# A change to a kernel

A Trainium2 kernel in Tile. Each change is traced through the code before it is run; then its result is given, and at the end why.

## The inputs

From the reference program:

~~~python
D_MODEL = 1024
BATCH = 1
SEQ = 512
DEPTH = 1
D_POOL = D_MODEL
POOL_GROUPS = 4
POOL_GROUP_DIM = D_POOL // POOL_GROUPS
POOL_WINDOWS = (2, 4, 8, 16)
D_MLSTM = D_MODEL
MLSTM_HEADS = 4
HEAD_DIM = D_MLSTM // MLSTM_HEADS
N_DIRS = 2
CONV_WIDTH = 5
CHUNK = 128
N_BRANCHES = 2
EPS = 1e-6
NEG_INIT = -1e30
SPLIT_SIZES = (D_POOL, D_POOL, D_MLSTM, D_MLSTM, D_MLSTM, D_MLSTM, D_MLSTM,
               2 * N_DIRS * MLSTM_HEADS, D_MODEL, D_MODEL)
D_IN = 2 * D_POOL + 5 * D_MLSTM + 2 * N_DIRS * MLSTM_HEADS + N_BRANCHES * D_MODEL
DEPTH_2 = 2
HEAD_DIM_2 = 64
A_Q_HEADS = 6
A_KV_HEADS = 2
WINDOW = 128
B_HEADS = 6
MOBA_BLOCK = 256
MOBA_TOPK = 3
MOBA_Q_CHUNK = 64
C_HEADS = 12
FOX_Q_BLOCK = 128
MEM_HEADS = 4
MEM_LEN = 256
EVEN_MIX = (A_Q_HEADS + B_HEADS + MEM_HEADS) * HEAD_DIM_2
ODD_MIX = (C_HEADS + MEM_HEADS) * HEAD_DIM_2
EVEN_IN = sum(EVEN_SPLIT)
ODD_IN = sum(ODD_SPLIT)
N_ALIBI = A_Q_HEADS + B_HEADS
NEG = -1e30
SCALE = HEAD_DIM_2 ** -0.5
def setup_inputs(seed=0):
    out = dict(first_inputs(seed))
    for name, value in second_inputs(seed + 1).items():
        if name != "x":
            out[name + "_2"] = value
    return out
def setup_inputs(seed=0):
    import zlib
    import numpy as np
    out = dict(_drawn_inputs(seed))
    spreads = {}
    factors = {'conv_qk_b': 8.0,
     'b_igate': 8.0,
     'e_norm_2': 8.0,
     'e_qk_norm_2': 8.0,
     'e_sinks_2': 5.937,
     'e_mem_norm_2': 8.0,
     'o_norm_2': 8.0,
     'o_qk_norm_2': 8.0,
     'o_mem_norm_2': 8.0}
    for name, (base, spread) in spreads.items():
        noise = np.random.default_rng([zlib.crc32(name.encode()), seed]).standard_normal(out[name].shape)
        drawn = base * np.exp(spread * noise) if base else spread * noise
        out[name] = __import__('jax').numpy.asarray(drawn.astype(out[name].dtype))
    for name, factor in factors.items():
        out[name] = (out[name] * factor).astype(out[name].dtype)
    return out
~~~

## The kernel

This version passes the check below. Parts that the changes do not touch are left out, as marked.

~~~python
from collections import deque
from contextlib import ExitStack
import concourse.bass as bass
import concourse.tile as tile
from concourse import mybir
F32 = mybir.dt.float32
F32R = mybir.dt.float32r
BF16 = mybir.dt.bfloat16
I32 = mybir.dt.int32
AF = mybir.ActivationFunctionType
OP = mybir.AluOpType
AX = mybir.AxisListType
T = 512
NT = 4
DM = 1024
KD = 8
WMAX = 272
EPS = 1e-6
BIG = 1e30
POOL_WINDOWS = (2, 4, 8, 16)
LO, HI = slice(0, 64), slice(64, 128)
def bcast_rows(ap, offset, dims):
    return bass.AP(tensor=ap.tensor, offset=ap.offset + offset, ap=[[0, 128]] + dims)
def blk(j):
    return slice(j * 128, j * 128 + 128)
def pack(sizes):
    where, used = {}, []
    for k, n in sorted(sizes.items(), key=lambda e: -e[1]):
        b = next((b for b, u in enumerate(used) if u + n <= 512), None)
        if b is None:
            b = len(used)
            used.append(0)
        where[k] = (b, used[b])
        used[b] += n
    return where, used
class Net:
    def __init__(self, tc, a, out, stop=None):
        self.tc, self.nc, self.a, self.out, self.stop = tc, tc.nc, a, out, stop
        self.active, self.waiting = [], deque()
        self.splits = iter(())
    def weight_list(self):
        a = self.a
        L = []
        def add(label, *pieces):
            L.append((label, pieces))
        w = a["w_in"][0]
        col = lambda m, c, n=256: m[:, c:c + n]
        add("v0", col(w, 4096), col(w, 7168, 16))
        for h in range(4):
            add(f"q{h}", col(w, 2048 + 256 * h))
            add(f"o{h}", col(w, 5120 + 256 * h))
            add(f"k{h}", col(w, 3072 + 256 * h))
            add(f"z{h}", col(w, 6144 + 256 * h))
            if h:
                add(f"v{h}", col(w, 4096 + 256 * h))
        mix = a["pool_mix_w"][0].rearrange("g c d -> (g c) d")
        u = lambda g: add(f"u{g}", col(w, 256 * g))
        za = lambda g: add(f"za{g}", col(w, 1024 + 256 * g))
        za(0), za(1), u(0), u(1)
        gb = lambda c: add(f"gb{c}", col(w, 8208 + 256 * c))
        pb = lambda c: add(f"pb{c}", col(a["w_proj_mlstm"][0], 256 * c))
        gb(0)
        add("m01", mix[0:512])
        za(2), u(2), za(3), u(3), pb(0)
        add("m23", mix[512:1024])
        for c in range(4):
            if c:
                gb(c), pb(c)
            add(f"ga{c}", col(w, 7184 + 256 * c))
            add(f"pa{c}", col(a["w_proj_pool"][0], 256 * c))
        outs = lambda m: [add(f"out{c}", col(m, 256 * c)) for c in range(4)]
        outs(a["w_out"][0])
        def mem(m):
            add("mk", col(m, 0))
            add("mv", col(m, 256))
        mem(a["e_w_mem_kv_2"][0])
        w = a["e_w_in_2"][0]
        for label, c in (("cm", 1792), ("c0", 0), ("c1", 256), ("c2", 512), ("z0", 2048), ("z1", 2304),
                         ("c4", 1024), ("c5", 1280), ("c3", 768), ("c6", 1536), ("zm", 2816), ("z2", 2560)):
            add(label, col(w, c))
        outs(a["e_w_out_2"][0])
        mem(a["o_w_mem_kv_2"][0])
        w = a["o_w_in_2"][0]
        qk = lambda p: add(f"qk{p}", col(w, 128 * p, 128), col(w, 768 + 128 * p, 128))
        z = lambda label, c: add(label, col(w, 2572 + 256 * c))
        cv = lambda c: add(f"cv{c}", col(w, 1536 + 256 * c))
        add("cm", col(w, 2304, 268))
        cv(0), qk(0), z("z0", 0), qk(1), cv(1), qk(2), z("z1", 1), qk(3), cv(2), qk(4), qk(5)
        z("zm", 3), z("z2", 2)
        outs(a["o_w_out_2"][0])
        self.wlist = L
        self.halves = [(i, h) for i, (_, p) in enumerate(L) for h in range(p[0].shape[0] // 512)]
        self.w32 = {}
        self.dma_i = self.w_i = 0
        self.split_i = -1
    def w_dma(self):
        if self.dma_i == len(self.halves):
            return
        i, h = self.halves[self.dma_i]
        self.dma_i += 1
        t = self.wp.tile([128, 4, WMAX], F32, name="w32", bufs=3)
        c = 0
        for ap in self.wlist[i][1]:
            n = ap.shape[1]
            self.nc.sync.dma_start(t[:, :, c:c + n], ap[h * 512:(h + 1) * 512].rearrange("(k p) c -> p k c", p=128))
            c += n
        self.w32[i, h] = t
    def w_split(self, i, pool=(0, 0, 0, 0)):
        nc = self.nc
        pieces = self.wlist[i][1]
        n = sum(p.shape[1] for p in pieces)
        wh = self.wp.tile([128, KD, WMAX], F32R, name="wh", bufs=2)
        wl = self.wp.tile([128, KD, WMAX], F32R, name="wl", bufs=2)
        self.wt = wh, wl
        for h in range(pieces[0].shape[0] // 512):
            if (i, h) not in self.w32:
                self.w_dma()
            t = self.w32.pop((i, h))
            for q in range(2):
                src = t[:, 2 * q:2 * q + 2, :n]
                s = slice(4 * h + 2 * q, 4 * h + 2 * q + 2)
                nc.scalar.copy(wh[:, s, :n], src)
                (nc.gpsimd if pool[2 * h + q] else nc.vector).tensor_sub(wl[:, s, :n], src, wh[:, s, :n].bitcast(F32))
                if q:
                    self.w_dma()
                yield
    def w(self, label):
        i = self.w_i
        assert self.wlist[i][0] == label, (self.wlist[i][0], label)
        if self.split_i != i:
            self.splits = self.w_split(i)
        for _ in self.splits:
            pass
        r = self.wt
        self.w_i = i + 1
        if i + 1 < len(self.wlist):
            self.split_i = i + 1
            self.splits = self.w_split(i + 1, (0, 1, 0, 1) if self.wlist[i + 1][0] in ("mk", "mv") else (0,) * 4)
        return r
    def tick(self):
        next(self.splits, None)
        if self.waiting and len(self.active) < 3 and (not self.active or self.active[-1][1] >= 4):
            self.active.append([self.waiting.popleft(), 0])
        for ch in list(self.active):
            ch[1] += 1
            try:
                next(ch[0])
            except StopIteration:
                self.active.remove(ch)
    def drain(self):
        while self.active or self.waiting:
            self.tick()
    def chain(self, g):
        self.waiting.append(g)
    def psum(self, tag):
        tag, bufs = ("mm", 3) if tag == "mm" else ("att", 5)
        return self.pp.tile([128, 512], F32, name=tag, tag=tag, bufs=bufs)
    def units_ct(self, w, x, nk=KD, k0=0):
        wh, wl = w
        xh, xl = x
        mm = self.nc.tensor.matmul
        for c in range(2):
            ps = self.psum("mm")
            for k in range(nk):
                if k == nk // 2:
                    self.tick()
                a, b = wh[:, k0 + k, blk(c)], wl[:, k0 + k, blk(c)]
                mm(ps, a, xh[:, k, :], start=(k == 0), stop=False)
                mm(ps, a, xl[:, k, :], start=False, stop=False)
                mm(ps, b, xh[:, k, :], start=False, stop=(k == nk - 1))
            yield c, ps
            self.tick()
    def mm_tc(self, ps, w, x, t, n=256, order=range(KD), first=True, last=True):
        wh, wl = w
        xh, xl = x
        mm = self.nc.tensor.matmul
        for i, k in enumerate(order):
            end = last and i == len(order) - 1
            mm(ps, xh[:, k, blk(t)], wh[:, k, :n], start=(first and i == 0), stop=False, skip_group_check=True)
            mm(ps, xh[:, k, blk(t)], wl[:, k, :n], start=False, stop=False, skip_group_check=True)
            mm(ps, xl[:, k, blk(t)], wh[:, k, :n], start=False, stop=end, skip_group_check=True)
    def units_tc(self, w, x, nt=NT, order=range(KD), before={}, tag="mm"):
        for tp in range(nt // 2):
            ps = self.psum(tag).rearrange("p (a b) -> p a b", a=2)
            for tt in range(2):
                t = 2 * tp + tt
                if t in before:
                    before[t]()
                self.mm_tc(ps[:, tt, :], w, x, t, order=order)
                if not tt:
                    self.tick()
            yield tp, ps
            self.tick()
    def units_t(self, w, x, n=256, order=range(KD), before={}):
        for t in range(NT):
            if t in before:
                before[t]()
            ps = self.psum("att")[:, :n]
            self.mm_tc(ps, w, x, t, n=n, order=order)
            yield t, ps
            self.tick()
    def split(self, h, l, src):
        self.nc.scalar.copy(h, src)
        self.nc.vector.tensor_sub(l, src, h.bitcast(F32))
    def rstd(self, pool, ss, n, cols, name):
        r = pool.tile([128, cols], F32, name=name, bufs=3)
        g = self.nc.gpsimd
        g.tensor_scalar(r, ss, 1.0 / n, EPS, op0=OP.mult, op1=OP.add)
        g.tensor_tensor(r, r, self.mhalf[:, :cols], op=OP.pow)
        return r
    def load_g(self, pool, ap, bufs=1):
        g = pool.tile([128, DM], F32, name="gb", bufs=bufs)
        self.nc.sync.dma_start(g, bcast_rows(ap, 0, [[1, DM]]))
        return g
    def norm_a(self, pool, src, gb):
        nc = self.nc
        ss = pool.tile([128, 1], F32, name="ss", bufs=2)
        self.sumsq(pool, src, ss)
        r = self.rstd(pool, ss, DM, 1, "xr")
        xn = pool.tile([128, DM], F32, name="xn", bufs=2)
        nc.vector.scalar_tensor_tensor(xn, src, r, gb, op0=OP.mult, op1=OP.mult)
        return xn
    def norm_b(self, xn, x, t):
        nc = self.nc
        xh, xl = x
        for hf in range(2):
            ps = self.psum("tp").rearrange("p (a b) -> p a b", a=4)
            for k in range(4):
                nc.tensor.transpose(ps[:, k, :], xn[:, blk(4 * hf + k)], self.ident)
            d = (slice(None), slice(4 * hf, 4 * hf + 4), blk(t))
            self.split(xh[d], xl[d], ps)
    def sumsq(self, pool, src, acc):
        junk = pool.tile([128, 1024], F32, name="junk", bufs=1)
        self.nc.scalar.activation(junk[:, :src.shape[-1]], src, AF.Square, accum_out=acc)
    def consts(self):
        nc, cp = self.nc, self.cp
        self.ident = ident = cp.tile([128, 128], F32, name="ident")
        nc.vector.memset(ident, 1.0)
# ... lines 239 to 242 left out
        self.mhalf = cp.tile([128, 8], F32, name="mhalf")
        nc.vector.memset(self.mhalf, -0.5)
        self.ones = cp.tile([1, 128], F32, name="ones")
        nc.vector.memset(self.ones, 1.0)
        self.identb = cp.tile([128, 128], BF16, name="identb")
        nc.vector.tensor_copy(self.identb, ident)
        self.maskb = cp.tile([128, 128], BF16, name="maskb")
        nc.vector.memset(self.maskb, 0.0)
        nc.gpsimd.affine_select(out=self.maskb, in_=self.maskb, pattern=[[-1, 128]], compare_op=OP.is_ge,
                                fill=BIG, base=0, channel_multiplier=1)
    def param_cols(self, rp):
        nc, a, cp = self.nc, self.a, self.cp
        r1 = rp.tile([128, 128], F32, name="r1")
# ... lines 256 to 260 left out
        r2 = rp.tile([16, 128], F32, name="r2")
# ... lines 262 to 266 left out
        ps = self.psum("tp")
        nc.tensor.transpose(ps[:, 0:128], r1, self.ident)
        nc.tensor.transpose(ps[:, 128:144], r2, self.ident[:16, :16])
        c1 = cp.tile([128, 144], F32, name="c1")
        nc.vector.tensor_copy(c1, ps[:, :144])
        c2 = cp.tile([128, 48], F32, name="c2")
# ... lines 273 to 283 left out
    def layer1(self):
        tc, nc, a = self.tc, self.nc, self.a
        right, st = ExitStack(), ExitStack()
        pool = lambda s, name, **kw: s.enter_context(tc.tile_pool(name=name, bufs=1, reuse_waits="tile", **kw))
        big = lambda p, n: (p.tile([128, KD, T], F32R, name=n + "h"), p.tile([128, KD, T], F32R, name=n + "l"))
        x = big(pool(right, "x1T", side="right"), "x")
        with tc.tile_pool(name="zz", bufs=1, reuse_waits="tile") as zp:
            hp = pool(st, "heads")
            self.vt = (hp.tile([128, NT, 258], F32R, name="vh"), hp.tile([128, NT, 258], F32R, name="vl"))
# ... lines 293 to 295 left out
            self.qpad = [hp.tile([128, T + 4], F32, name=f"qpad{c}") for c in range(2)]
# ... lines 297 to 299 left out
            with tc.tile_pool(name="pre", bufs=1, reuse_waits="tile", side="right") as pre, tc.manual_schedule():
# ... lines 301 to 309 left out
            with tc.tile_pool(name="pool", bufs=1, reuse_waits="tile") as pl:
# ... lines 311 to 326 left out
    def start1(self, pre, hp, x):
        nc, a = self.nc, self.a
        xt = [pre.tile([128, DM], F32, name=f"xt{t}") for t in range(NT)]
        load = lambda t: nc.sync.dma_start(xt[t], a["x"][0, blk(t), :])
        grow = pre.tile([1, DM], F32, name="grow")
        nc.sync.dma_start(grow, a["norm_pre_g"])
# ... lines 333 to 341 left out
        gc = hp.tile([128, NT, 128], F32, name="gcol")
        nc.gpsimd.memset(gc, 0.0)
        self.gwide = [hp.tile([128, 640], F32, name=n, tag=n)[:, :T] for n in ("pH0", "pH1", "pH2", "pH3", "pL0")]
# ... lines 345 to 348 left out
        for hf in range(2):
            nc.tensor.matmul(gps[hf], self.ones, grow[:, 512 * hf:512 * hf + 512], start=True, stop=True)
        ss = pre.tile([128, NT, 2], F32, name="ss")
        junk = pre.tile([128, DM], F32, name="junk")
        half = lambda hf: slice(512 * hf, 512 * hf + 512)
        xn, pt, ps = {}, {}, {}
        def square(t):
            if t == 0:
                nc.scalar.activation(junk[:, half(0)], xt[t][:, half(0)], AF.Square, accum_out=ss[:, t, 0:1])
                nc.vector.tensor_tensor_reduce(out=junk[:, half(1)], in0=xt[t][:, half(1)], in1=xt[t][:, half(1)],
                                               op0=OP.mult, op1=OP.add, scale=1.0, scalar=0.0,
                                               accum_out=ss[:, t, 1:2])
                nc.gpsimd.tensor_tensor(ss[:, t, 0:1], ss[:, t, 0:1], ss[:, t, 1:2], op=OP.add)
            else:
                nc.scalar.activation(junk, xt[t], AF.Square, accum_out=ss[:, t, 0:1])
        def norm(t):
            r = self.rstd(pre, ss[:, t, 0:1], DM, 1, "xr")
            xn[t] = pre.tile([128, DM], F32, name="xn", bufs=2)
            for hf in range(2):
                nc.vector.scalar_tensor_tensor(xn[t][:, half(hf)], xt[t][:, half(hf)], r, gps[hf],
                                               op0=OP.mult, op1=OP.mult)
        def turn(t):
            for hf in range(2):
                pt[t, hf] = self.psum("tp").rearrange("p (a b) -> p a b", a=4)
                for k in range(4):
                    nc.tensor.transpose(pt[t, hf][:, k, :], xn[t][:, blk(4 * hf + k)], self.ident)
        def xsplit(t, hf):
            d = (slice(None), slice(4 * hf, 4 * hf + 4), blk(t))
            self.split(x[0][d], x[1][d], pt[t, hf])
        def mm(t, k0, k1):
            if not k0:
                ps[t] = self.psum("mm")[:, :272]
            self.mm_tc(ps[t], w, x, t, n=272, order=range(k0, k1), first=not k0, last=k1 == KD)
        def evac(t):
            p = ps[t]
            self.split(self.vt[0][:, t, :256], self.vt[1][:, t, :256], p[:, :256])
            nc.vector.tensor_copy(gc[:, t, :].rearrange("p (k d h) -> p k d h", k=2, d=2)[:, :, :, 0:4],
                                  p[:, 256:272].rearrange("p (d k h) -> p k d h", d=2, k=2))
        square(0)
        norm(0)
        turn(0)
        self.split_i, self.splits = 0, self.w_split(0, (0, 0, 0, 1))
        next(self.splits)
        square(1)
        xsplit(0, 0)
        next(self.splits)
        xsplit(0, 1)
        w = self.wt
        norm(1)
        mm(0, 0, 4)
        turn(1)
        next(self.splits)
        next(self.splits)
        assert self.w("v0") is w
        mm(0, 4, 8)
        square(2)
        for hf in range(2):
            xsplit(1, hf)
        norm(2)
        for t in range(1, NT):
            mm(t, 0, 2)
            evac(t - 1)
            self.tick()
            if t + 1 < NT:
# ... lines 413 to 417 left out
                if t + 2 < NT:
                    norm(t + 2)
            else:
                self.chain(prm)
            mm(t, 2, 8)
        evac(NT - 1)
        self.tick()
        self.chain(self.gates(hp, gc))
    def gates(self, hp, gc):
        nc, a = self.nc, self.a
        gbias = hp.tile([128, 1], F32, name="gbias")
# ... lines 429 to 433 left out
        ps = self.psum("tp")
        for t in range(NT):
            nc.tensor.transpose(ps[:, blk(t)], gc[:, t, :], self.ident)
        g, e, ls, F, M = self.gwide
        nc.vector.tensor_scalar_add(g, ps, gbias)
# ... lines 439 to 442 left out
        nc.vector.scalar_tensor_tensor(ls[LO], f, 0.0, e[HI], op0=OP.min, op1=OP.subtract)
        fw, bw = slice(0, 4), slice(32, 36)
        rev = lambda t: t[bw, ::-1]
        nc.vector.tensor_tensor_scan(F[fw], e[fw], ls[fw], 0.0, op0=OP.mult, op1=OP.add)
# ... lines 447 to 457 left out
        ps = self.psum("tp").rearrange("p (a b c) -> p a b c", a=2, b=4)
        for t in range(NT):
            nc.tensor.transpose(ps[:, 0, t, :], g[LO, blk(t)], self.ident[:64, :64])
            nc.tensor.transpose(ps[:, 1, t, :], F[LO, blk(t)], self.ident[:64, :64])
        cc = hp.tile([128, 2, 4, 64], F32, name="ccol")
        nc.vector.tensor_copy(cc, ps)
        self.ccol = lambda i, d, h: cc[:, 0, i, 32 * d + h:32 * d + h + 1]
        self.encol = lambda i, d, h: cc[:, 1, i, 32 * d + h:32 * d + h + 1]
    def conv_silu(self, hp, ps, ch, dst, c):
        nc = self.nc
        qp = self.qpad[c]
        nc.scalar.copy(qp[:, 2:T + 2], ps)
        acc = hp.tile([128, T], F32, name="acc", bufs=2)
        nc.scalar.activation(acc, ps, AF.Identity, scale=self.conv_w(2, ch), bias=self.conv_b(ch))
        for j in (0, 1, 3, 4):
            nc.vector.scalar_tensor_tensor(acc, qp[:, j:j + T], self.conv_w(j, ch), acc, op0=OP.mult, op1=OP.add)
        th = qp[:, 2:T + 2]
        nc.scalar.activation(th, acc, AF.Tanh, scale=0.5)
        nc.vector.scalar_tensor_tensor(acc, th, 1.0, acc, op0=OP.add, op1=OP.mult)
        self.split(dst[0][:, c, :], dst[1][:, c, :], acc)
    def head_units(self, hp, h, x, yb):
        nc = self.nc
        pair = lambda n: (hp.tile([128, 2, T], F32R, name=n + "h"), hp.tile([128, 2, T], F32R, name=n + "l"))
        q, k = pair("q"), pair("k")
        for c, ps in self.units_ct(self.w(f"q{h}"), x):
            self.conv_silu(hp, ps, 2 * h + c, q, c)
        G = hp.tile([128, NT, 256], F32, name="G", bufs=2)
        for tp, ps in self.units_tc(self.w(f"o{h}"), x):
            nc.scalar.activation(G[:, 2 * tp:2 * tp + 2, :], ps, AF.Tanh, scale=0.5)
        for c, ps in self.units_ct(self.w(f"k{h}"), x):
            self.conv_silu(hp, ps, 8 + 2 * h + c, k, c)
        for tp, ps in self.units_tc(self.w(f"z{h}"), x):
            s = slice(2 * tp, 2 * tp + 2)
            tz = hp.tile([128, 2, 256], F32, name="tz", bufs=1)
            nc.scalar.activation(tz, ps, AF.Tanh, scale=0.5)
# ... lines 493 to 495 left out
        if h:
            for tp, ps in self.units_tc(self.w(f"v{h}"), x):
                s = slice(2 * tp, 2 * tp + 2)
                self.split(self.vt[0][:, s, :256], self.vt[1][:, s, :256], ps)
    def mlstm(self, hp, h, q, k, G, yb):
        nc = self.nc
        mm = nc.tensor.matmul
        vh, vl = self.vt
        mb = hp.tile([128, 2, T], F32, name="mb", bufs=1)
        nc.sync.dma_start(mb, bcast_rows(self.mscr, h * T, [[32 * T, 2], [1, T]]))
        pH, pL = [], []
        for i in range(NT):
            ps = self.psum("att")
            for kt in range(2):
                mm(ps, k[0][:, kt, blk(i)], q[0][:, kt, :], start=(kt == 0), stop=False)
                mm(ps, k[0][:, kt, blk(i)], q[1][:, kt, :], start=False, stop=False)
                mm(ps, k[1][:, kt, blk(i)], q[0][:, kt, :], start=False, stop=(kt == 1))
            nf, nb = T - 128 * i, 128 * (i + 1)
            dd = hp.tile([128, 640], F32, name="dd", bufs=2)
# ... lines 515 to 522 left out
            h_ = hp.tile([128, 640], F32R, name=f"pH{i}")
            l_ = hp.tile([128, 640], F32R, name=f"pL{i}")
# ... lines 525 to 530 left out
        for j in range(NT):
            po = []
            for d in range(2):
                p = self.psum("att")
                ii = range(j + 1) if d == 0 else range(j, NT)
                for i in ii:
                    c = 128 * (j - i) if d == 0 else T - 128 * i + 128 * j
                    cs = slice(c, c + 128)
                    mm(p[:, :258], pH[i][:, cs], vh[:, i, :], start=(i == ii[0]), stop=False)
                    mm(p[:, :258], pH[i][:, cs], vl[:, i, :], start=False, stop=False)
                    mm(p[:, :258], pL[i][:, cs], vh[:, i, :], start=False, stop=(i == ii[-1]))
                po.append(p)
            with self.tc.high_priority(offset=150):
                dn = hp.tile([128, 2], F32, name="dn", bufs=2)
# ... lines 545 to 549 left out
                hb = hp.tile([128, 256], F32, name="hb", bufs=4)
# ... lines 551 to 553 left out
                ss = hp.tile([128, 1], F32, name="hss", bufs=2)
                sq = hp.tile([128, 256], F32, name="hsq", bufs=1)
# ... lines 556 to 563 left out
        for j in range(NT):
            for c in range(2):
                nc.tensor.transpose(pt[c][:, blk(j)], hbs[j][:, blk(c)], self.ident)
            if j % 2:
                yield
# ... lines 569 to 573 left out
    def za_units(self, zp, g, x):
        nc = self.nc
        zz = zp.tile([128, 2, T], F32, name="zz", bufs=2)
        for c, ps in self.units_ct(self.w(f"za{g}"), x):
            nc.scalar.activation(zz[:, c, :], ps, AF.Tanh, scale=0.5)
            nc.vector.scalar_tensor_tensor(zz[:, c, :], zz[:, c, :], 1.0, ps, op0=OP.add, op1=OP.mult)
        return zz
    def u_units(self, pl, g, x):
        nc = self.nc
        w = POOL_WINDOWS[g]
        r = (pl.tile([128, 2, T], F32R, name="plh", bufs=2), pl.tile([128, 2, T], F32R, name="pll", bufs=2))
        for c, ps in self.units_ct(self.w(f"u{g}"), x):
            u = pl.tile([128, 544], F32, name="u", bufs=2)
# ... lines 587 to 589 left out
            s = pl.tile([128, 544], F32, name="s1", bufs=2)
            nc.vector.tensor_add(s[:, 1:544], u[:, 0:543], u[:, 1:544])
            lo, hi, step = 1, 544, 1
            while 2 * step < w:
                n = pl.tile([128, 544], F32, name="s2", bufs=2)
# ... lines 595 to 602 left out
    def mix_units(self, w, g, pooled, zz, ya):
        nc = self.nc
        for c, ps in self.units_ct(w, pooled, nk=2, k0=2 * (g % 2)):
            z, ct = zz[:, c, :], 2 * g + c
            nc.vector.scalar_tensor_tensor(z, ps, self.pool_s(ct), z, op0=OP.mult, op1=OP.mult)
            self.split(ya[0][:, ct, :], ya[1][:, ct, :], z)
    def pool_path(self, pl, zp, mp, zz, x, ya, yb):
        nc = self.nc
        self.edge = edge = pl.tile([128, 4, 16], F32, name="edge")
# ... lines 612 to 630 left out
    def gate_units(self, mp, br, c, x):
        th = mp.tile([128, 2, T], F32, name="mth", bufs=2)
        for e, ps in self.units_ct(self.w(f"g{'ab'[br]}{c}"), x):
            self.nc.scalar.activation(th[:, e, :], ps, AF.Tanh, scale=0.5, bias=self.merge_b(br, 2 * c + e))
        return th
    def proj_units(self, th, br, c, y):
        for e, ps in self.units_ct(self.w(f"p{'ab'[br]}{c}"), y):
            self.nc.vector.scalar_tensor_tensor(th[:, e, :], th[:, e, :], 1.0, ps, op0=OP.add, op1=OP.mult)
        return th
    def merge_half(self, mp, br, c, x, y):
        return self.proj_units(self.gate_units(mp, br, c, x), br, c, y)
    def out1(self, pool, scr):
        nc, a = self.nc, self.a
        gb = self.load_g(pool, a["norm_post_g"], bufs=3)
        X = [pool.tile([128, DM], F32, name=f"X{t}") for t in range(NT)]
        ssp = pool.tile([128, NT, 4], F32, name="ssp")
        def evac(c, t, ps):
            cs = slice(256 * c, 256 * c + 256)
            nc.vector.tensor_mul(X[t][:, cs], ps, gb[:, cs])
            self.sumsq(pool, ps, ssp[:, t, c:c + 1])
        self.out_start(self.mg, (0, 1, 2, 3, 4, 5))
        self.out_units(evac, self.mg, (6, 7))
        self.gb = self.load_g(pool, a["e_norm_2"], bufs=3)
        self.xn = {}
        for t, ps in self.units_t(self.w("out3"), self.mg):
            evac(3, t, ps)
            ss = pool.tile([128, 1], F32, name="oss", bufs=2)
            nc.vector.reduce_sum(ss, ssp[:, t, :], axis=AX.X)
            r = self.rstd(pool, ss, DM, 1, "or")
            xr = pool.tile([128, DM], F32, name="xres", bufs=2)
            nc.sync.dma_start(xr, a["x"][0, blk(t), :])
            nc.vector.scalar_tensor_tensor(X[t], X[t], r, xr, op0=OP.mult, op1=OP.add)
            nc.sync.dma_start(scr[blk(t), :], X[t])
            if t < 2:
                self.xn[t] = self.norm_a(pool, X[t], self.gb)
        return X
    def mem_prep(self, pool, g):
        nc = self.nc
        self.memT = m = (pool.tile([128, KD, 256], F32R, name="memh"), pool.tile([128, KD, 256], F32R, name="meml"))
        gb = self.load_g(pool, g, bufs=3)
        def load(t):
            mt = pool.tile([128, DM], F32, name="memx", bufs=1)
            nc.sync.dma_start(mt, self.a["mem_2"][0, blk(t), :])
            return mt
        mt = load(0)
        for t in range(2):
            for _ in range(2 if t else 5):
                yield
            xn = self.norm_a(pool, mt, gb)
            if not t:
                mt = load(1)
            for _ in range(3):
                yield
            self.norm_b(xn, m, t)
    def boundary(self, pool, X, x):
        nc = self.nc
        m = self.memT
        w = self.w("mk")
        for _, ps in self.units_tc(w, m, nt=2):
            self.mem_kn = self.head_norm(ps)
        def turn(t):
            self.norm_b(self.xn.pop(t), x, t)
            if t + 2 < NT:
                self.xn[t + 2] = self.norm_a(pool, X[t + 2], self.gb)
        w = self.w("mv")
        for _, ps in self.units_tc(w, m, nt=2, before={1: lambda: turn(0)}):
            self.mem_v = self.memp.tile([128, 2, 256], F32, name="memv")
            nc.scalar.copy(self.mem_v, ps)
        turn(1)
        return {1: lambda: turn(2), 2: lambda: turn(3)}
    def head_norm(self, ps):
        na, w = ps.shape[1:]
        qn = self.hn.tile([128, 2, w], F32, name=f"qn{w}", bufs=4)
        self.head_norm_to(qn[:, :na, :], ps)
        return qn
    def head_norm_to(self, qn, ps):
        nc, pool = self.nc, self.hn
        na, w = ps.shape[1:]
        nh = w // 64
        n = na * nh
        sq = pool.tile([128, 2, 256], F32, name="sq", bufs=1)
        nc.scalar.activation(sq[:, :na, :w], ps, AF.Square)
        ss = pool.tile([128, 8], F32, name="qss", bufs=2)
        heads = lambda t: t.rearrange("p a (h d) -> p a h d", d=64)
        nc.vector.reduce_sum(ss[:, :n].rearrange("p (a h) -> p a h", a=na), heads(sq[:, :na, :w]), axis=AX.X)
        r = self.rstd(pool, ss[:, :n], 64, n, f"qr{n}")
        nc.vector.tensor_tensor(heads(qn), heads(ps),
                                r.rearrange("p (a h) -> p a h", a=na)[:, :, :, None].to_broadcast([128, na, nh, 64]),
                                op=OP.mult)
    def q_stack(self, pool, pt, g, rows=(LO, HI)):
        nc = self.nc
        r = []
        for e, src in enumerate((LO, HI)):
            hi = rows[e]
            lo = HI if hi == LO else LO
            q = pool.tile([128, T], F32R, name="qe" if e == 0 else "qo", bufs=2)
            nc.scalar.activation(q[hi], pt[src], AF.Copy, scale=g[src])
            nc.vector.scalar_tensor_tensor(q[lo], pt[src], g[src], q[hi].bitcast(F32), op0=OP.mult, op1=OP.subtract)
            r.append(q)
        return r
    def k_stack(self, pool, pt, g, nm, n=T, bufs=1):
        nc = self.nc
        ke = pool.tile([128, n], F32R, name=f"ke{nm}", bufs=bufs)
        ko = pool.tile([128, n], F32R, name=f"ko{nm}", bufs=bufs)
        kl = pool.tile([128, n], F32R, name=f"kl{nm}", bufs=bufs)
        nc.scalar.activation(ke[LO], pt[LO], AF.Copy, scale=g[LO])
        nc.scalar.activation(ko[HI], pt[HI], AF.Copy, scale=g[HI])
        nc.vector.scalar_tensor_tensor(kl[LO], pt[LO], g[LO], ke[LO].bitcast(F32), op0=OP.mult, op1=OP.subtract)
        nc.vector.scalar_tensor_tensor(kl[HI], pt[HI], g[HI], ko[HI].bitcast(F32), op0=OP.mult, op1=OP.subtract)
        nc.vector.tensor_copy(ke[HI], ke[LO].bitcast(F32))
        nc.vector.tensor_copy(ko[LO], ko[HI].bitcast(F32))
        return ke, ko, kl
    def pair_t(self, qn, c0, nt=NT):
        pt = self.psum("tp")
        for t in range(nt):
            self.nc.tensor.transpose(pt[:, blk(t)], qn[t // 2][:, t % 2, c0:c0 + 128], self.ident)
        return pt[:, :nt * 128]
    def scores(self, ps, q, k, kl, rows, t, s0, s1, last=True):
        mm = self.nc.tensor.matmul
        mm(ps, q[:, blk(t)], k[:, s0:s1], start=True, stop=False)
        mm(ps, q[rows, blk(t)], kl[rows, s0:s1], start=False, stop=last)
    def attend(self, pool, prep, done, span, v, bias=None, sink=None, fox=False):
        nc = self.nc
        mm = nc.tensor.matmul
        yield
        qk = prep()
        yield
        yield
        spans = [span(j) for j in range(NT)]
        width = {j: s1 - s0 for j, (s0, s1) in enumerate(spans)}
        bank, used = pack(width)
        off = {j: sum(width[i] for i in range(j)) for j in range(NT)}
        tot = sum(width.values())
        ni = max(s1 for _, s1 in spans) // 128
        js = {i: [j for j in range(NT) if spans[j][0] <= i * 128 < spans[j][1]] for i in range(ni)}
        tbank, tused = pack({i: 128 * len(js[i]) for i in js})
        tbase = [sum(tused[:b]) for b in range(len(tused))]
        P = {}
        for hh in range(2):
            q, k, kl, rows = qk[hh]
            ps = [self.psum("att") for _ in used]
            view = {j: ps[bank[j][0]][:, bank[j][1]:bank[j][1] + width[j]] for j in range(NT)}
            for j in range(NT):
                self.scores(view[j], q, k, kl, rows, j, *spans[j], last=not fox)
                if fox:
                    mm(view[j][:, width[j] - 128:], self.identb, self.maskb, start=False, stop=True)
            mn = pool.tile([128, NT], F32, name="mn", bufs=3)
            rs = pool.tile([128, NT], F32, name="rs", bufs=3)
            p = pool.tile([128, 1280], F32, name="p", bufs=3)
            pj = lambda j: p[:, off[j]:off[j] + width[j]]
            if bias is None:
                for b in range(len(used)):
                    j0 = [j for j in range(NT) if bank[j][0] == b]
                    nc.vector.tensor_reduce(mn[:, j0[0]:j0[-1] + 1],
                                            ps[b][:, :used[b]].rearrange("p (a b) -> p a b", a=len(j0)),
                                            axis=AX.X, op=OP.min)
            else:
                bf = bias(hh)
            for j in range(NT):
                src = view[j]
                if bias is not None:
                    nc.vector.tensor_tensor_reduce(out=pj(j), in0=src, in1=bf(j), op0=OP.add, op1=OP.min,
                                                   scale=1.0, scalar=3e38 if sink is None else sink[hh][0],
                                                   accum_out=mn[:, j:j + 1])
                    src = pj(j)
                nc.scalar.activation(pj(j), src, AF.Exp, scale=-1.0, bias=mn[:, j:j + 1], accum_out=rs[:, j:j + 1])
            if sink is not None:
                es = pool.tile([128, NT], F32, name="es", bufs=2)
                nc.scalar.activation(es, mn, AF.Exp, bias=sink[hh][1])
                nc.vector.tensor_add(rs, rs, es)
            nc.vector.reciprocal(rs, rs)
            for j in range(NT):
                nc.vector.tensor_scalar_mul(pj(j), pj(j), rs[:, j:j + 1])
            P[hh] = p
            yield
        yield
        PT = {}
        for hh in range(2):
            p = P[hh]
            pt = pool.tile([128, 1280], F32, name="PT", bufs=2)
            for b in range(len(tused)):
                ps = self.psum("tp")
                for i in js:
                    if tbank[i][0] == b:
                        for n, j in enumerate(js[i]):
                            c = off[j] + i * 128 - spans[j][0]
                            o = tbank[i][1] + 128 * n
                            nc.tensor.transpose(ps[:, o:o + 128], p[:, c:c + 128], self.ident)
                dst, src = pt[:, tbase[b]:tbase[b] + tused[b]], ps[:, :tused[b]]
                if b % 2:
                    nc.vector.tensor_copy(dst, src)
                else:
                    nc.scalar.copy(dst, src)
            PT[hh] = pt
            yield
        yield
        out = self.psum("att")
        for i in js:
            c = slice(js[i][0] * 128, js[i][-1] * 128 + 128)
            o = tbase[tbank[i][0]] + tbank[i][1]
            for hh in range(2):
                mm(out[64 * hh:64 * hh + 64, c], v(hh, i), PT[hh][:, o:o + 128 * len(js[i])],
                   start=(i == 0), stop=(i == ni - 1), skip_group_check=True)
        done(out)
    def z_units(self, label, x):
        nc = self.nc
        for e, ps in self.units_ct(self.w(label), x):
            z = self.yp.tile([128, T], F32, name="zs", bufs=6)
            nc.scalar.activation(z, ps, AF.Tanh, scale=0.5)
            nc.vector.scalar_tensor_tensor(z, z, 1.0, ps, op0=OP.add, op1=OP.mult)
            yield e, z
    def gate_y(self, out, z, i):
        self.nc.vector.scalar_tensor_tensor(z, out, 0.5, z, op0=OP.mult, op1=OP.mult)
        self.split(self.y[0][:, i, :], self.y[1][:, i, :], z)
    def result(self, i):
        def done(out):
            if i in self.Z:
                self.gate_y(out, self.Z.pop(i), i)
            else:
                r = self.yp.tile([128, T], F32, name="zs", bufs=6)
                self.nc.scalar.copy(r, out)
                self.R[i] = r
        return done
    def gates_z(self, label, i, x):
        for e, z in self.z_units(label, x):
            if i + e in self.R:
                self.gate_y(self.R.pop(i + e), z, i + e)
            else:
                self.Z[i + e] = z
    def mem_pair(self, pool, p, cm, kg, qg):
        def prep():
            k = self.k_stack(self.memp, self.pair_t([self.mem_kn], 128 * p, nt=2), self.gain(kg), f"m{p}", 256)
            q = self.q_stack(pool, self.pair_t(cm, 128 * p), self.qgain(qg))
            return [(q[hh], k[hh], k[2], (LO, HI)[hh]) for hh in range(2)]
        return self.attend(pool, prep, self.result(6 + p), lambda j: (0, 256),
                           lambda hh, i: self.mem_v[:, i, (2 * p + hh) * 64:(2 * p + hh) * 64 + 64])
    def qk_units(self, label, x):
        return [self.head_norm(ps) for _, ps in self.units_tc(self.w(label), x)]
    def layer2(self, pool, x, cm):
        nc, a = self.nc, self.a
        slope = [2.0 ** (-8.0 * (h + 1) / 12) for h in range(12)]
        base = pool.tile([128, T], F32, name="base")
        bi = pool.tile([128, 1280], I32, name="p", bufs=3)[:, :T]
        nc.gpsimd.iota(bi, pattern=[[-1, T]], base=384, channel_multiplier=1)
        nc.vector.tensor_copy(base, bi)
        nc.gpsimd.affine_select(out=base, in_=base, pattern=[[-1, T]], compare_op=OP.is_ge, fill=BIG,
                                base=384, channel_multiplier=1)
        bw = pool.tile([128, 256], F32, name="bw")
        nc.gpsimd.affine_select(out=bw, in_=base[:, 256:512], pattern=[[1, 256]], compare_op=OP.is_gt, fill=BIG,
                                base=0, channel_multiplier=-1)
        sk = pool.tile([128, 2, 6], F32, name="sk")
        nc.sync.dma_start(sk[:, 1, :], bcast_rows(a["e_sinks_2"], 0, [[1, 6]]))
        nc.vector.tensor_scalar_mul(sk[:, 0, :], sk[:, 1, :], -1.0)
        def table(h):
            t = pool.tile([128, T], F32, name="tab", bufs=1)
            if h < 6:
                nc.vector.tensor_scalar_mul(t[:, 256:512], bw, slope[h])
                return lambda j: t[:, 384:512] if j == 0 else t[:, 256:512]
            nc.vector.tensor_scalar_mul(t, base, slope[h])
            return lambda j: t[:, 384 - 128 * j:512]
        vt = lambda: pool.tile([128, NT, 128], F32, name="av", bufs=3)
# ... lines 892 to 896 left out
        for tp, ps in self.units_tc(self.w("c2"), x):
# ... lines 898 to 900 left out
        def swa(p):
            def prep():
                if p == 0:
                    kv.extend(self.k_stack(pool, self.pair_t(c1, 128), self.gain(1), "b", bufs=2))
                kvh = [(2 * p + hh) // 3 for hh in range(2)]
                rows = [(LO, HI)[n] for n in kvh]
                q = self.q_stack(pool, self.pair_t(*((c0, 128 * p) if p < 2 else (c1, 0))), self.qgain(0), rows)
                return [(q[hh], kv[kvh[hh]], kv[2], rows[hh]) for hh in range(2)]
            sink = [(sk[:, 0, h:h + 1], sk[:, 1, h:h + 1]) for h in (2 * p, 2 * p + 1)]
            return self.attend(pool, prep, self.result(p), lambda j: (max(0, j - 1) * 128, j * 128 + 128),
                               lambda hh, i: av[:, i, (2 * p + hh) // 3 * 64:(2 * p + hh) // 3 * 64 + 64],
                               bias=lambda hh: table(2 * p + hh), sink=sink)
        def moba(p, qc, kc, bv):
            def prep():
                q = self.q_stack(pool, self.pair_t(*qc), self.qgain(2))
                k = self.k_stack(pool, self.pair_t(*kc), self.gain(3), "b", bufs=2)
                return [(q[hh], k[hh], k[2], (LO, HI)[hh]) for hh in range(2)]
            return self.attend(pool, prep, self.result(3 + p), lambda j: (0, j * 128 + 128),
                               lambda hh, i: bv[:, i, hh * 64:hh * 64 + 64], bias=lambda hh: table(6 + 2 * p + hh))
# ... lines 920 to 925 left out
        for tp, ps in self.units_tc(self.w("c5"), x):
# ... lines 927 to 931 left out
        for tp, ps in self.units_tc(self.w("c6"), x):
            for p in range(2):
                nc.scalar.copy(bv[1 + p][:, 2 * tp:2 * tp + 2, :], ps[:, :, blk(p)])
        self.chain(moba(1, (c3, 0), (c4, 128), bv[1]))
        self.chain(moba(2, (c3, 128), (c5, 0), bv[2]))
# ... lines 937 to 940 left out
    def fox_gates(self, pool, cfc):
        nc, a = self.nc, self.a
        fb = pool.tile([128, 1], F32, name="fb")
# ... lines 944 to 946 left out
        ps = self.psum("tp")
        for t in range(NT):
            nc.tensor.transpose(ps[0:12, blk(t)], cfc[:, t, :], self.ident)
        w = pool.tile([128, 1280], F32, name="p", bufs=3)
        f, e = w[0:12, 0:512], w[0:12, 512:1024]
        cs = pool.tile([128, 1280], F32, name="p", bufs=3)[0:12, :512]
# ... lines 953 to 961 left out
    def layer3(self, pool, x, cm, cfc):
# ... lines 963 to 967 left out
        def cv(c):
            ts = [pool.tile([128, NT, 128], F32, name="cv", bufs=3) for _ in range(2)]
            for tp, ps in self.units_tc(self.w(f"cv{c}"), x):
                for e in range(2):
                    nc.scalar.copy(ts[e][:, 2 * tp:2 * tp + 2, :], ps[:, :, blk(e)])
            cvs[2 * c], cvs[2 * c + 1] = ts
        def fox(p):
            c = self.qk_units(f"qk{p}", x)
            cb = pool.tile([128, 2, T], F32, name="cb", bufs=2)
            nc.sync.dma_start(cb, bcast_rows(self.cscr, 2 * p * T, [[T, 2], [1, T]]))
            def prep():
                q = self.q_stack(pool, self.pair_t(c, 0), self.qgain(6))
                k = self.k_stack(pool, self.pair_t(c, 128), self.gain(7), "c", bufs=2)
                return [(q[hh], k[hh], k[2], (LO, HI)[hh]) for hh in range(2)]
            self.chain(self.attend(pool, prep, self.result(p), lambda j: (0, j * 128 + 128),
                                   lambda hh, i: cvs[p][:, i, hh * 64:hh * 64 + 64],
                                   bias=lambda hh: (lambda j: cb[:, hh, 0:128 * j + 128]), fox=True))
        cv(0), fox(0)
        self.gates_z("z0", 0, x)
        fox(1), cv(1), fox(2)
        self.gates_z("z1", 2, x)
        fox(3), cv(2), fox(4), fox(5)
        self.gates_z("zm", 6, x)
        self.gates_z("z2", 4, x)
        self.out_start(self.y, (0, 1, 2, 3, 6, 7))
        self.drain()
    def out_res(self, X, scr_in, dst, after=None):
        nc = self.nc
        for t in range(NT):
            nc.sync.dma_start(X[t], scr_in[blk(t), :])
        def evac(c, t, ps):
            cs = slice(256 * c, 256 * c + 256)
            nc.vector.tensor_add(X[t][:, cs], X[t][:, cs], ps)
            nc.sync.dma_start(dst[blk(t), cs], X[t][:, cs])
        self.out_units(evac, self.y, (4, 5))
        for t, ps in self.units_t(self.w("out3"), self.y):
# ... lines 1004 to 1006 left out
    def out_start(self, y, order):
        w = self.w("out0")
        ps = [self.psum("att").rearrange("p (a b) -> p a b", a=2) for _ in range(2)]
        for t in range(NT):
            self.mm_tc(ps[t // 2][:, t % 2, :], w, y, t, order=order, first=(t % 2 == 0), last=False)
            self.tick()
        self.out0 = w, ps
    def out_units(self, evac, y, order):
        w, ps = self.out0
        for tp in range(2):
            for tt in range(2):
                self.mm_tc(ps[tp][:, tt, :], w, y, 2 * tp + tt, order=order, first=False)
            self.tick()
            for tt in range(2):
                evac(0, 2 * tp + tt, ps[tp][:, tt, :])
        for c in range(1, 3):
            for tp, ps in self.units_tc(self.w(f"out{c}"), y):
                for tt in range(2):
                    evac(c, 2 * tp + tt, ps[:, tt, :])
    def build(self):
        with ExitStack() as top:
            self.top = top
            top.enter_context(self.tc.manual_schedule(engines={mybir.EngineType.PE}))
            self.body()
    def body(self):
        tc, nc, a = self.tc, self.nc, self.a
        pool = lambda name, **kw: self.top.enter_context(tc.tile_pool(name=name, bufs=1, reuse_waits="tile", **kw))
        scope = lambda name: tc.tile_pool(name=name, bufs=1, reuse_waits="tile")
# ... lines 1035 to 1042 left out
        xT = lambda: (xp.tile([128, KD, T], F32R, name="xh"), xp.tile([128, KD, T], F32R, name="xl"))
        with scope("out1") as pl:
            self.chain(self.mem_prep(pl, a["e_mem_norm_2"]))
            X = self.out1(pl, scr[0])
            self.drain()
            if self.stop == 1:
                self.dump(X)
            else:
                x = xT()
                turns = self.boundary(pl, X, x)
# ... lines 1053 to 1058 left out
        yt = lambda: (self.yp.tile([128, KD, T], F32R, name="yh"), self.yp.tile([128, KD, T], F32R, name="yl"))
# ... lines 1060 to 1063 left out
        with scope("out2") as pl:
            self.chain(self.mem_prep(pl, a["o_mem_norm_2"]))
            X = [pl.tile([128, DM], F32, name=f"X{t}") for t in range(NT)]
            self.xn, self.gb = {}, self.load_g(pl, a["o_norm_2"], bufs=3)
            def after(t):
                if t < 2:
                    self.xn[t] = self.norm_a(pl, X[t], self.gb)
# ... lines 1071 to 1077 left out
            cfc = self.hn.tile([128, NT, 12], F32, name="cfc")
            cm = []
            for t, ps in self.units_t(w, x, n=268, before=turns):
                nc.vector.tensor_copy(cfc[:, t, :], ps[:, 0:12])
                if t % 2 == 0:
                    cm.append(self.hn.tile([128, 2, 256], F32, name="qn256", bufs=4))
# ... lines 1084 to 1087 left out
        with scope("out3") as pl:
            self.out_res([pl.tile([128, DM], F32, name=f"X{t}") for t in range(NT)], scr[1], self.out[0])
    def dump(self, X):
        for t in range(NT):
            self.nc.sync.dma_start(self.out[0, blk(t), :], X[t])
_INS = ["x", "norm_pre_g", "w_in", "conv_qk_w", "conv_qk_b", "b_igate", "b_fgate", "pool_mix_w", "pool_scale",
        "mlstm_norm_g", "w_proj_pool", "w_proj_mlstm", "b_merge", "w_out", "norm_post_g", "mem_2", "e_norm_2",
        "e_w_in_2", "e_qk_norm_2", "e_sinks_2", "e_mem_norm_2", "e_w_mem_kv_2", "e_w_out_2", "o_norm_2", "o_w_in_2",
        "o_qk_norm_2", "o_b_f_2", "o_mem_norm_2", "o_w_mem_kv_2", "o_w_out_2"]
def kernel(**inputs):
    import numpy as np
    import concourse.bacc as bacc
    from concourse.bass_utils import run_bass_kernel_spmd
    nc = bacc.Bacc("TRN2", target_bir_lowering=False, num_devices=1)
    arrays, aps = {}, {}
    for name in _INS:
        arr = np.ascontiguousarray(inputs[name])
        arrays[f"in_{name}_dram"] = arr
        aps[name] = nc.dram_tensor(f"in_{name}_dram", arr.shape, mybir.dt.from_np(arr.dtype), kind="ExternalInput").ap()
    out = nc.dram_tensor("out_0_dram", (1, T, DM), F32, kind="ExternalOutput").ap()
# ... lines 1108 to 1112 left out
~~~

## The check

Each version is built for the chip and then run in the instruction-level simulator with its race detector on. The run must end, and the outputs must be finite and agree with the reference within bounds. A version can fail by a data race, a semaphore race, a deadlock, NaN or inf, wrong values, a read of memory that it has not written, or a refusal by the build. The simulator fills memory that was never written with NaN and refuses most reads of bytes that still belong to an earlier tile. Tile gives a tile its slot at its first write; tiles of one tag take their slots in the order in which the code first writes them, while other ready work may be reordered; a deadlock over slots is found when the kernel is built.

## Change 1, to the kernel above

~~~diff
--- before.py
+++ after.py
@@ -135,7 +135,7 @@
         self.w_i = i + 1
         if i + 1 < len(self.wlist):
             self.split_i = i + 1
-            self.splits = self.w_split(i + 1, (0, 1, 0, 1) if self.wlist[i + 1][0] in ("mk", "mv") else (0,) * 4)
+            self.splits = self.w_split(i + 1)
         return r
     def tick(self):
         next(self.splits, None)
@@ -745,10 +745,6 @@
         for t in range(nt):
             self.nc.tensor.transpose(pt[:, blk(t)], qn[t // 2][:, t % 2, c0:c0 + 128], self.ident)
         return pt[:, :nt * 128]
-    def scores(self, ps, q, k, kl, rows, t, s0, s1, last=True):
-        mm = self.nc.tensor.matmul
-        mm(ps, q[:, blk(t)], k[:, s0:s1], start=True, stop=False)
-        mm(ps, q[rows, blk(t)], kl[rows, s0:s1], start=False, stop=last)
     def attend(self, pool, prep, done, span, v, bias=None, sink=None, fox=False):
         nc = self.nc
         mm = nc.tensor.matmul
@@ -771,9 +767,15 @@
             ps = [self.psum("att") for _ in used]
             view = {j: ps[bank[j][0]][:, bank[j][1]:bank[j][1] + width[j]] for j in range(NT)}
             for j in range(NT):
-                self.scores(view[j], q, k, kl, rows, j, *spans[j], last=not fox)
-                if fox:
-                    mm(view[j][:, width[j] - 128:], self.identb, self.maskb, start=False, stop=True)
+                mm(view[j], q[:, blk(j)], k[:, slice(*spans[j])], start=(bank[j][1] == 0), stop=False,
+                   skip_group_check=True)
+            if fox:
+                for j in range(NT):
+                    mm(view[j][:, width[j] - 128:], self.identb, self.maskb, start=False, stop=False,
+                       skip_group_check=True)
+            for j in range(NT):
+                mm(view[j], q[rows, blk(j)], kl[rows, slice(*spans[j])], start=False, stop=True,
+                   skip_group_check=True)
             mn = pool.tile([128, NT], F32, name="mn", bufs=3)
             rs = pool.tile([128, NT], F32, name="rs", bufs=3)
             p = pool.tile([128, 1280], F32, name="p", bufs=3)
~~~

### Trace

1. Hunks in order.
 - `w()`: the `pool` argument for labels "mk" and "mv" disappears, so `w_split` takes its default `(0, 0, 0, 0)`. This touches `w32` (3 buffers), `wh`/`wl` (2 buffers each), and the engine of two `tensor_sub` calls.
 - `scores` is deleted.
 - `attend`: one loop over j that issued main, residual and (for fox) mask becomes three loops. Main goes first for all j, then the mask, then the residual. The main product's `start=True` becomes `start=(bank[j][1] == 0)`, the mask's stop becomes False, and `skip_group_check=True` is on all of them. This touches the PSUM tiles of tag "att" (5 buffers).

2. Hunk one. `(nc.gpsimd if pool[2 * h + q] else nc.vector).tensor_sub(wl[:, s, :n], src, wh[:, s, :n].bitcast(F32))`. With zeros, all four quarters of "mk"/"mv" go to the Vector engine. For h=0,q=1 the slice s is 2:4, for h=1,q=1 it is 6:8, the same bytes as before. Both inputs start at partition 0, so they lie in one quadrant, and the hang that the Trainium skill's VectorE page ties to inputs in different quadrants does not arise from this instruction. All tiles are in SBUF. `wh` is written by `nc.scalar.copy` directly in front, a dependency that Tile records. The generator's yield count is unchanged at four, so `tick` advances as before. Only the engine load moves.

3. Hunk two. Who still calls `self.scores`? The only printed call was in `attend`, and that one is replaced. `mm` is bound in `attend` by `mm = nc.tensor.matmul`. `slice(*spans[j])` gives slice(s0, s1), and the old `t` was j, so `blk(j)` selects the same queries. Operand shapes agree: for moba j=2, out [128, 384], q [128, 128], k[:, 0:384].

4. Is the new loop order legal on row groups? The residual uses `q[rows, ...]`, 64 contraction rows, against 128 for the main product. Within one head `rows` is constant, so the four consecutive residuals are on one row group. The old code alternated 128-row and 64-row products into the same view; the new code has fewer switches between the two forms, and every partial overlap in rows it still has, it had before. No new pair of disjoint row tiles meets in one bank here: LO and HI belong to different hh, with fresh `ps` tiles.

5. Now the starts. `pack` must be run by hand for each span family, because `bank[j][1] == 0` names the view at column 0, not the first one issued.
 Memory pairs: span (0, 256) for all j, widths 256 x 4. The sort is stable, so j=0 -> (0, 0), j=1 -> (0, 256), j=2 -> (1, 0), j=3 -> (1, 256). Issue order 0, 1, 2, 3: starts True, False, True, False. In each bank the start comes first; it clears the bits of the whole 2 KiB bank, and the second view's first product finds clear bits and overwrites. The residual then adds on set bits. Here the idiom is right, and it also matches `out_start`, where `first=(t % 2 == 0)`.

6. Sliding window: spans (0,128), (0,256), (128,384), (256,512), so widths 128, 256, 256, 256. Sorted by falling size: j=1, 2, 3, 0. j=1 -> (0, 0); j=2 -> (0, 256), used 512; j=3 -> (1, 0), used 256; j=0: bank 0 is full, bank 1 has 256 + 128 = 384 <= 512, so (1, 256).
 Issue order by the loop `for j in range(NT)`:
 - j=0: bank 1, columns 256:384, start = (256 == 0) = False.
 - j=1: bank 0, start True.
 - j=2: bank 0, columns 256:512, start False; bits clear, overwrite.
 - j=3: bank 1, columns 0:256, start True.
 So in bank 1 the product without start is issued before the one with start.

7. What happens to j=0's columns? The Trainium skill's PSUM page states that `first_mm` clears the has_written bits of the whole bank on the quadrants written, data kept, and that a later matmul without it overwrites where the bit is clear. All outputs span 128 partitions, so all four quadrants are covered. Trip by trip for columns 256:384 of bank 1:
 - main j=0: adds onto, or overwrites, whatever the slot held; bits set.
 - main j=3, start True: bits of all 512 columns cleared, j=0's data kept.
 - residual j=0, start False: bits clear, so it overwrites the main product with `q[rows] . kl[rows]` alone.
 The reader then sees the correction term only, which is the rounding remainder of k in F32R. The scores of query block 0 are gone.

8. Could the order on the TensorEngine be different and save it? `build` enters `manual_schedule(engines={PE})`, so the written order is kept, and matmuls complete in program order. Any order that kept the main j=3 between the main j=0 and the residual j=0 has the same loss. `skip_group_check=True` turns off the objection to interleaved groups, and no printed line stops it at build time.

9. Causal spans (moba, fox): widths 128, 256, 384, 512. Sorted: j=3 -> (0, 0); j=2 -> (1, 0), used 384; j=1: 640 does not fit bank 1, so (2, 0); j=0: 384 + 128 = 512 -> (1, 384). Loop order: j=0 start False in bank 1, j=1 True in bank 2, j=2 True in bank 1, j=3 True in bank 0. Again j=2's start clears the bits under j=0. In moba the residual then replaces j=0's scores. In fox the mask product is next: it overwrites j=0's columns with 0 and BIG, and the residual adds to that. Causality holds, but q.k is lost there too.

10. Is the mask's new place a fault by itself? For j=1, 2, 3 of fox, `view[j][:, width[j] - 128:]` has set bits from its own main product, so BIG is added; residual after it gives BIG or the full score. Unmasked elements get 0 and then the residual. Those three blocks stay right apart from order of addition.

11. Does the first j=0 product, which may add to the slot's old contents, leave NaN or a stale read behind? The "att" slots have by then been used by many finite products, in layer 1's `units_t` and `mlstm` among others. Whatever sum lands there, step 7's residual (or fox's mask) overwrites it before any engine reads it. A matmul into a fresh tile without start is also what `out_start` does at odd t, though there a start has cleared the bits first. Whether the simulator would count the accumulate onto set bits as a read of an earlier tile's bytes, the Trainium skill does not say; it stays a lesser possibility.

12. Size of the error. Query rows 0:128 of every sliding-window, moba and fox head use scores made of bias plus a tiny remainder. The gains `e_qk_norm_2` and `o_qk_norm_2` are scaled by 8, so true scores are large and the softmax sharp, while the faulty one follows the bias or sinks. Values stay finite: the exponent is min-shifted from the same data, and the row sum is positive. The outputs of the first 128 tokens depart far beyond rounding.

13. Weighing. Hunks one and two close. Memory pairs are sound. The certain fault on every schedule is the start on the view at column 0 while j=0 sits behind it in a shared bank and is issued earlier, met first in the sliding-window heads. It raises no error and should appear as finite, wrong output. A refusal of the stale accumulate ranks second.

Verdict before the run: it gives wrong values (chance of passing: 3 in 100).

### Result

The version read memory that it had not written, or went out of bounds.

~~~text
RuntimeError: Attempt to read data for psum tensor att_6929 (id: 230) accessed memory that's potentially conflicting with
  - att_6814 (line 157, 
~~~

## Trying a fix

Steps 6 and 9 found the order fault and step 11 this form of it: query block 0's startless product into `att_6929` accumulates onto bytes of the earlier tile `att_6814`. Line 157 belongs to that earlier tile's entry, where the message is cut. Each bank's column-0 view must go first.

~~~diff
--- before.py
+++ after.py
@@ -767,5 +767,5 @@
             ps = [self.psum("att") for _ in used]
             view = {j: ps[bank[j][0]][:, bank[j][1]:bank[j][1] + width[j]] for j in range(NT)}
-            for j in range(NT):
+            for j in sorted(range(NT), key=lambda j: bank[j]):
                 mm(view[j], q[:, blk(j)], k[:, slice(*spans[j])], start=(bank[j][1] == 0), stop=False,
                    skip_group_check=True)
~~~

Sorted by bank and column, the sliding window issues j = 1, 2, 3, 0 and the causal spans 3, 2, 0, 1. Every startless first product then meets bits cleared by its own bank's start and overwrites, as in `out_start`. Mask and residual loops follow all starts, so their order is free. No tile or slot count changes. The remaining risk is a hidden fault in the Vector move or in the new rounding order, which looks small. Chance of passing: 91 in 100.

The patched version passed the check.

The run confirms that issuing each bank's column-0 view first cures the fault; the patched version was not run on a chip. That no startless first product then precedes its bank's start follows from `pack`. The three loops and the mask's new place stay, and only the order of the main products changes. The move of the "mk" and "mv" subtractions to the Vector engine passed with the rest and was not tested alone. No other printed place needs mending.

## Why change 1 failed

The rule is in the check and in the Trainium skill's PSUM page: the simulator refuses most reads of bytes that still belong to an earlier tile, and a matmul without start adds, so reads, wherever the written bit is set.

A chip would be harmed (not run): j=0 adds to old sums where the written bits are set, then the later start clears its bits, and the residual, or fox's mask, overwrites its main product. The old `scores` was protected by `start=True` directly followed by that view's own products, with the next view started afterwards.

The trace in hindsight. Steps 5 to 9 found the misplaced start, and their packing recounts hold. Step 11 went wrong in its weighing. It said the residual "overwrites it before any engine reads it", treated only a later engine's read as a read, and set the accumulate down as a lesser possibility. The check's rule on an earlier tile's bytes and the PSUM page's rule for set bits, with `psum` recycling five "att" buffers and with step 6's own first trip, "j=0: bank 1, columns 256:384, start = (256 == 0) = False", gives the refusal before the overwrite.

Step 13 inherited the error with "It raises no error" and ranked the refusal second, although the refused add comes earlier in issue order than the cleared bits of step 7. Both effects have one root, and the patched version has neither. Step 12's wrong values were never reached in a run.

To carry over. When one start serves several views packed into a PSUM bank, list the real issue order against the packed columns. If the first matmul into a recycled tile lacks start and nothing has written those bytes for the new tile, count its accumulate, where the written bits are set, as a read of the earlier tile, which this checker refuses. A start issued after another view of its bank also clears that view's bits on the quadrants written, so that view's next matmul there overwrites its sum.
